# A change to a kernel

A Trainium2 kernel in raw Bass. Each change is traced through the code before it is run; then its result is given, and at the end why.

## The inputs

From the reference program:

~~~python
D_MODEL = 2048
BATCH = 1
SEQ = 256
DEPTH = 1
HEAD_DIM = 128
MOBA_HEADS = 8
MOBA_BLOCK = 256
MOBA_TOPK = 3
DSA_HEADS = 8
IDX_HEADS = 16
IDX_DIM = 64
DSA_TOPK_MAX = 256
D_FF = 4 * D_MODEL
ROPE_THETA = 10000.0
Q_CHUNK = 32
RMS_EPS = 1e-6
MOBA_W = MOBA_HEADS * HEAD_DIM
DSA_W = DSA_HEADS * HEAD_DIM
IN_SIZES = (3 * MOBA_W, 3 * DSA_W, IDX_HEADS * IDX_DIM, IDX_DIM, IDX_HEADS, D_MODEL, D_MODEL)
D_IN = 3 * MOBA_W + 3 * DSA_W + IDX_HEADS * IDX_DIM + IDX_DIM + IDX_HEADS + 2 * D_MODEL
MIX_WIDTH = D_MODEL
DSWA_HEADS = (MIX_WIDTH // 2) // HEAD_DIM
DSWA_CONFIGS = ((128, 1), (512, 4), (2048, 16))
ROT_DIM = HEAD_DIM // 4
ROPE_THETA_2 = 500000.0
MLA_HEADS = (MIX_WIDTH // 2) // HEAD_DIM
Q_LORA_RANK = 512
KV_LORA_RANK = 512
QK_NOPE_DIM = 128
QK_ROPE_DIM = 64
V_HEAD_DIM = 128
D_FF_2 = 4 * D_MODEL
Q_BLOCK = 128
NORM_EPS = 1e-6
NEG_INF = -1e30
A_WIDTH = DSWA_HEADS * HEAD_DIM
IN_COLS = 3 * A_WIDTH + Q_LORA_RANK + KV_LORA_RANK + QK_ROPE_DIM
def setup_inputs(seed=0):
    out = dict(first_inputs(seed))
    for name, value in second_inputs(seed + 1).items():
        if name != "x":
            out[name + "_2"] = value
    return out
def setup_inputs(seed=0):
    import zlib
    import numpy as np
    out = dict(_drawn_inputs(seed))
    spreads = {}
    factors = {'g_pre_mix': 2.67,
     'g_post_mix': 4.01,
     'g_pre_ffn': 6.216,
     'g_post_ffn': 5.18,
     'q_latent_norm_2': 8.0,
     'kv_latent_norm_2': 2.726,
     'norm_attn_post_2': 4.732,
     'norm_mlp_pre_2': 4.114,
     'norm_mlp_post_2': 4.998}
    for name, (base, spread) in spreads.items():
        noise = np.random.default_rng([zlib.crc32(name.encode()), seed]).standard_normal(out[name].shape)
        drawn = base * np.exp(spread * noise) if base else spread * noise
        out[name] = __import__('jax').numpy.asarray(drawn.astype(out[name].dtype))
    for name, factor in factors.items():
        out[name] = (out[name] * factor).astype(out[name].dtype)
    return out
~~~

## The kernel

This version passes the check below. Parts that the changes do not touch are left out, as marked.

~~~python
from collections import deque
from contextlib import ExitStack
import numpy as np
import concourse.bass as bass
from concourse import mybir
ALU = mybir.AluOpType
ACT = mybir.ActivationFunctionType
F32 = mybir.dt.float32
F32R = mybir.dt.float32r
I32 = mybir.dt.int32
AX_X = mybir.AxisListType.X
D = 2048
# ... lines 13 to 17 left out
SCALE = 128.0 ** -0.5
MLA_SCALE = 192.0 ** -0.5
# ... lines 20 to 28 left out
C_ID, C_COS, C_SIN, C_ICOS, C_ISIN, C_FREQ, C_N = 0, 128, 256, 512, 576, 704, 752
# ... lines 30 to 48 left out
X_TILES = [(k, min(2, k1 - k)) for k0, k1 in zip(PHASES, PHASES[1:]) for k in range(k0, k1, 2)]
# ... lines 50 to 59 left out
def slab_chunks(name):
    _, _, width, k0, k1 = SLABS[name]
# ... lines 62 to 64 left out
    pieces = [list(range(k, min(k + per, k1))) for k in range(k0, k1, per)]
    return [pieces[i:i + 2] for i in range(0, len(pieces), 2)]
def plan():
# ... lines 68 to 93 left out
    ada = [("a", c, j) for c in (3 * D, 3 * D + 1024, 2 * D, 2 * D + 1024, 4 * D, 4 * D + 1024) for j in range(8)]
# ... lines 95 to 101 left out
    kind, name, i = event
# ... lines 103 to 105 left out
        k0, k1 = PHASES[name:name + 2]
# ... lines 107 to 117 left out
        free = [i for i in last if i < RAW or n < until[5 if i >= 5 else 3]]
# ... lines 119 to 123 left out
class Signal:
    counting = True
    def __init__(self, sem):
        self.sem, self.n, self.at = sem, 0, {}
    def tick(self, *keys):
        self.n += 1
        for k in keys:
            assert self.at.get(k, self.n) == self.n, k
            self.at[k] = self.n
        return self.sem, 1
    def __call__(self, key):
        return self.sem, 1 if Signal.counting else self.at[key]
class Tally:
    def op(self, *args, **kw):
        return self
    matmul = transpose = activation = op
    tensor_tensor = tensor_scalar = scalar_tensor_tensor = tensor_copy = tensor_reduce = op
# ... lines 141 to 146 stand in the diff
    def wait_ge(self, sem, value):
        if self.seen.get(sem, 0) < value:
            self.seen[sem] = value
            self.eng.wait_ge(sem, value)
# ... lines 151 to 174 left out
    kind = task[0]
# ... lines 176 to 182 left out
def work_order():
    events = plan()
    items, pieces, parts = [], [], {}
    side, held, pending, tiles = deque(), deque(), [], deque()
    at = {"pos": 0, "ring": 0, "done": None}
    slots = [None] * RING
    def add(*item):
        items.append(item)
    def later(*task):
        side.append([task, 0])
    def steps(k=1):
        while k > 0 and side:
            task, i = side[0]
            if i == segments(task):
                side.popleft()
                continue
            side[0][1] += 1
            add("seg", task, i)
            k -= 1
    def finish(*task):
        while any(t == task for t, _ in side):
            steps(1)
# ... lines 205 to 211 stand in the diff
        if room is None:
            slot, before = at["ring"] % RING, slots[at["ring"] % RING]
            slots[slot] = len(pieces)
            at["ring"] += 1
# ... lines 216 to 222 stand in the diff
    def split(n, room=None):
        if n < len(events) and events[n][0] == "g" and n not in parts:
            for j in range(len(slab_chunks(events[n][1])[events[n][2]])):
                split_piece(n, j, room and room[j])
    def ada(n):
        add("ada", n)
        return [n] if events[n][2] == {"s": 15, "p": 3, "a": 7}[events[n][0]] else []
    def colsum(n):
# ... lines 231 to 239 left out
    def products():
        while held:
            add("product", held.popleft())
    def evac(name, t, b):
# ... lines 244 to 250 left out
    def run(name, rate=1, head=None, tail=None, room=None, begin=0):
        i, total = begin, len(slab_chunks(name))
        width = SLABS[name][2]
        while i < total:
# ... lines 255 to 257 left out
            hooks = {(0, nb - 1): lambda: steps(max(1, rate // 2))}
            many = 1
            if head is not None and i == 0:
                many, hooks = 3, head
            if tail is not None and i == total - 3:
                many, hooks = 3, tail
# ... lines 264 to 295 left out
            else:
                for t in range(2):
                    for b in range(nb):
                        cut, between = hooks.get((t, b, "within"), (0, None))
                        if cut:
                            add("bank", name, ps[:cut], t, b, i == 0, False)
                            between()
# ... lines 303 to 309 stand in the diff
            for m in due:
                colsum(m)
            pending.extend(sums)
            if hooks is head:
                split(nx)
# ... lines 315 to 405 stand in the diff
            for s in range(2):
                if g == 0 and s == 0:
                    after(c, f"{f}u00")
                    if c in LATE:
                        add("spread")
                    add("row", f, 0)
                else:
                    run(f"{f}u{g}{s}")
                if not tall(f"{f}u{g}{s}"):
                    later("gm", f, g, s)
            for s in range(2):
# ... lines 417 to 424 stand in the diff
    def first_sums(*ns):
        for n in ns:
            ada(n)
            add("rowvec", n)
            if n == 0:
                add("xnorm")
# ... lines 431 to 476 left out
    run("ya0")
    later("mix", 0)
    run("ga1")
    finish("mix", 0)
    run("ya1")
    add("row", "mix", 1)
# ... lines 483 to 489 stand in the diff
    later("latents")
    run("kr2")
    run("q2")
    finish("latents")
# ... lines 494 to 501 left out
    run("v2")
    later("attention", "D")
    add("row", "att", 0)
    for s in range(2):
# ... lines 506 to 512 stand in the diff
    add("total2", 3, 1)
    update(3, 1, 0, 4)
# ... lines 515 to 520 stand in the diff
    def sb(name, shape, dt=F32):
        return ctx.enter_context(nc.sbuf_tensor(name, shape, dt))
    def sem(name):
        return ctx.enter_context(nc.semaphore(f"s_{name}"))
# ... lines 525 to 529 left out
    with ExitStack() as early:
        raw += [early.enter_context(nc.sbuf_tensor(f"raw{RAW + i}", [128, 2048], F32)) for i in range(RAW_EARLY)]
    U = sb("U", [128, 16, 2, 256], F32R)
    wh = [sb(f"wh{i}", [128, 1024], F32R) for i in range(RING)]
    wl = [sb(f"wl{i}", [128, 1024], F32R) for i in range(RING)]
# ... lines 535 to 541 stand in the diff
    CAUS = sb("CAUS", [128, 384])
    DB = sb("DB", [128, 384])
    QKT = sb("QKT", [128, 512])
    RT = sb("RT", [128, 512])
    TMP = sb("TMP", [128, 512])
# ... lines 547 to 553 left out
    RS = sb("RS", [128, 8])
# ... lines 555 to 559 left out
    RN = sb("RN", [128, 2])
    bank = [ctx.enter_context(nc.psum_tensor(f"ps{i}", [128, 512], F32)) for i in range(8)]
# ... lines 562 to 567 left out
    colsum, rowvec = signal("colsum"), signal("rowvec")
    hi, evac_a, high, scaled = signal("hi"), signal("evac_a"), signal("high"), signal("scaled")
    copied, expd, root, squared = signal("copied"), signal("expd"), signal("root"), signal("squared")
    silu_exp, xq, sine, tail_sq = signal("silu_exp"), signal("xq"), signal("sine"), signal("tail_sq")
    xnorm_v, affine_v = signal("xnorm_v"), signal("affine_v")
    lo, acc, summed, mods = signal("lo"), signal("acc"), signal("summed"), signal("mods")
    evac_v, halves, roped, stat = signal("evac_v"), signal("halves"), signal("roped"), signal("stat")
    maxed, recip, prob, picked = signal("maxed"), signal("recip"), signal("prob"), signal("picked")
    weighed, silu, angle, product = signal("weighed"), signal("silu"), signal("angle"), signal("product")
    mixed, xnew, rowed, affine = signal("mixed"), signal("xnew"), signal("rowed"), signal("affine")
    diagonal, across, spread = signal("diagonal"), signal("across"), signal("spread")
    idn = CT[:, C_ID:C_ID + 128]
    events, items, pieces = work_order()
# ... lines 581 to 588 left out
    def Mu(u, n, pat=None, **kw):
        v = M[:, u * 1024:(u + n) * 1024]
        return v.rearrange(pat, **kw) if pat else v
    def m2(u):
        return Mu(u, 2, "p (t n) -> p t n", t=2)
    def m4(u):
        return Mu(u, 4, "p (t n) -> p t n", t=2)
# ... lines 596 to 624 left out
        kind = stage(name)
        if kind == "down":
            return b == 0 and (name[:2] == "ob" or name[2] == "0")
        return kind in ("first", "gate", "up") or (kind == "m" and b == 0)
# ... lines 629 to 663 left out
    def att_ready(A):
# ... lines 665 to 668 left out
        if A == "M":
            return [(roped, ("uq", 1)), *in_m("uq0"), *in_m("uq1"), *in_m("ukv0"), *in_m("ukv1")]
        return [(roped, ("q2", 1)), (roped, ("k2", 1)), *in_m("q2"), *in_m("k2"), *in_m("v2")]
# ... lines 672 to 683 stand in the diff
    def cl_scale(c, k):
        if c == 0:
            return AV[:, 3, k:k + 1]
# ... lines 687 to 693 stand in the diff
    def turn_place(task, seg):
        kind = task[0]
        if kind == "turnx":
            k, nk = X_TILES[task[1]]
            return task, 5 + task[1] % 2, k, HT[:, k:k + nk]
# ... lines 699 to 707 left out
        k0, _, j = REST[seg]
        return (*task, seg), 4 + j // 2, k0 + j, HT[:, k0 + j:k0 + j + 2]
    def turn_keys(task, seg):
        kind, k = task[0], turn_place(task, seg)[2]
# ... lines 712 to 720 left out
    def arrived(n):
        i, turn, _ = place[n]
# ... lines 723 to 728 left out
        kind, q, _ = events[n]
        return {"p": 256, "a": 1024}.get(kind) or 256 * (PHASES[q + 1] - PHASES[q])
    def mods_key(n):
        kind, c, _ = events[n]
# ... lines 733 to 735 left out
    def x_part(p, t):
        k, nk = X_TILES[p]
# ... lines 738 to 740 left out
    def sync(e):
        e.dma_start(VT[:, :], vecs).then_inc(vec_in, 16)
        for t in range(2):
            e.dma_start(X[:, t, :], x_in[0, 128 * t:128 * t + 128, :]).then_inc(x_landed[t], 16)
# ... lines 745 to 753 left out
        for t in range(2):
            for half in range(2):
                a = slice(1024 * half, 1024 * half + 1024)
                e.wait_ge(*xnew((3, t, 2 * half + 1)))
                e.dma_start(view[:, t, a], X[:, t, a]).then_inc(stored, 16)
        e.wait_ge(stored, 64)
    def gpsimd(e):
# ... lines 761 to 764 left out
        e.wait_ge(*halves(("o", "B", 7)))
        e.dma_start(DB[:, :], masks[1]).then_inc(ln_in, 16)
        e.wait_ge(*halves(("o", "A", 7)))
        e.dma_start(Mu(4, 2), rows[R_GT1].partition_broadcast(128)).then_inc(row_in[R_GT1], 16)
        for t in range(2):
            for b in range(2):
                e.wait_ge(*evac_v(("ya1", t, b)))
        e.dma_start(Mu(6, 2), rows[R_GPM].partition_broadcast(128)).then_inc(row_in[R_GPM], 16)
# ... lines 773 to 778 stand in the diff
        e.wait_ge(*product(("oa1", 1, 1)))
        e.dma_start(Mu(4, 2), rows[R_NMP].partition_broadcast(128)).then_inc(row_in[R_NMP], 16)
    def tensor(e):
        free = {b: () for b in range(8)}
        def bank_mm(name, ps, t, b, first, last):
# ... lines 784 to 789 left out
            for p in ps:
                H, L = piece_memory(p)
                ks = pieces[p]["ks"]
                for j, k in enumerate(ks):
# ... lines 794 to 798 left out
                    e.wait_ge(*halves(ready))
                    e.wait_ge(*hi(p))
                    e.matmul(o, ah, H[:, c:c + bw], start=k == k0, stop=False)
                    e.matmul(o, al, H[:, c:c + bw], start=False, stop=False)
                    e.wait_ge(*lo(p))
# ... lines 804 to 858 left out
        def column_sums(n):
# ... lines 860 to 888 left out
        def pair(task, seg, src, ready):
            key, b, k, _ = turn_place(task, seg)
            for s, q in free[b]:
                e.wait_ge(*s(q))
            for i in range(2):
                for t in range(2):
                    s, q = ready(t, k + i)
                    e.wait_ge(*s(q))
                    ins = e.transpose(bank[b][:, 256 * i + 128 * t:256 * i + 128 * t + 128], src(t, k + i), idn)
            ins.then_inc(*turned.tick(key))
            if task[0] in ("gm", "mix"):
                free[b] = [(halves, turn_keys(task, seg)[-1])]
            else:
                free[b] = [(scaled, (*task, seg))]
# ... lines 903 to 920 left out
        def turn_mix(task, seg):
            s = task[1]
            pair(task, seg, lambda t, k: m4(8)[:, t, 1024 * s + 128 * k:1024 * s + 128 * k + 128],
                 lambda t, k: (mixed, (s, t, k // 4)))
        def turn_latents(task, seg):
            if seg:
                pair(task, seg, lambda t, k: m2(4)[:, t, 128 * k:128 * k + 128],
# ... lines 928 to 943 stand in the diff
            for s, k in free[7]:
                e.wait_ge(*s(k))
            e.wait_ge(ones_set, 1)
            e.wait_ge(*diagonal(1))
            ins = e.matmul(bank[7][:, 0:256], ONES[:, :], DIAG, start=True, stop=True)
            ins.then_inc(*across.tick("g"))
            free[7] = [(spread, "g")]
        def thin_turned(name, w):
            for s, k in free[7]:
                e.wait_ge(*s(k))
            e.wait_ge(*evac_a((name, 0, 0)))
# ... lines 955 to 995 left out
        def attention(task, seg):
# ... lines 997 to 1048 left out
            if 0 <= h < 8:
# ... lines 1050 to 1059 left out
                if rope_key:
                    for s, k in free[7]:
                        e.wait_ge(*s(k))
                    for t in range(2):
                        ins = e.transpose(bank[7][0:64, 256 + 128 * t:384 + 128 * t], uq(t)[:, h, 128:192], idn)
                    ins.then_inc(*turned.tick(("qr", A, h)))
                    free7.append((copied, ("qr", A, h)))
            if free7:
# ... lines 1068 to 1074 stand in the diff
                thin(*what)
            elif kind == "tile":
                tile(*what)
            elif kind == "colsum":
                column_sums(*what)
# ... lines 1080 to 1089 left out
    def scalar(e):
        tmp = [None]
        ztile = [None] * 4
        def split(p):
            n, before = pieces[p]["n"], pieces[p]["before"]
            H, _ = piece_memory(p)
            c, w = pieces[p]["c"], pieces[p]["w"]
            e.wait_ge(*arrived(n))
            if before is not None:
                e.wait_ge(*gemm(("piece", before)))
            e.activation(H, raw[place[n][0]][:, c:c + w], ACT.Copy).then_inc(*hi.tick(p))
        def x_norm():
# ... lines 1102 to 1111 left out
        def float_out(task, seg, scale, shift):
# ... lines 1113 to 1116 left out
            nk = X_TILES[task[1]][1] if task[0] == "turnx" else 2
            for i in range(nk):
                kw = dict(scale=scale(k + i))
# ... lines 1120 to 1127 left out
        def x_turn(p):
            k, nk = X_TILES[p]
# ... lines 1130 to 1132 left out
            for t in range(2):
                e.activation(x_part(p, t), X[:, t, 128 * k:128 * k + 128 * nk], ACT.Identity,
                             scale=RS[:, t:t + 1]).then_inc(*xq.tick((p, t)))
# ... lines 1136 to 1153 left out
        def turn_const(task, seg):
            key, b, _, d = turn_place(task, seg)
            e.wait_ge(*turned(key))
            e.activation(d[:, :, 0, :], bank[b][:, :].rearrange("p (k n) -> p k n", k=2), ACT.Copy,
                         scale=1.0 if task[0] == "gm" else 0.5).then_inc(*high.tick(key))
        def turn_latents(task, seg):
# ... lines 1160 to 1167 left out
            e.wait_ge(*stat("lat"))
            e.activation(RS[:, 0:4], RS[:, 0:4], ACT.Sqrt).then_inc(*root.tick("lat"))
            e.wait_ge(*stat("rlat"))
            for t in range(2):
                for i in range(2):
                    a = m2(4)[:, t, 512 * i:512 * i + 512]
                    e.activation(a, a, ACT.Identity,
                                 scale=RS[:, 2 * t + i:2 * t + i + 1]).then_inc(*affine.tick(("lat", t, i)))
# ... lines 1176 to 1218 stand in the diff
                e.wait_ge(*xnew((c, t, 3)))
                if t:
                    e.wait_ge(*tail_sq((c, 0, 3)))
                e.activation(Mu(0, 2), X[:, t, :], ACT.Square,
                             accum_out=SS[:, 8 + 4 * t:9 + 4 * t]).then_inc(*tail_sq.tick((c, t, 3)))
            e.wait_ge(*stat(("n", c)))
            e.activation(RN[:, :], RN[:, :], ACT.Sqrt).then_inc(*root.tick(("n", c)))
# ... lines 1226 to 1234 stand in the diff
        def rotary(task, seg):
            if seg in (1, 3):
                dst = M[:, 4384:4480] if seg == 1 else ROT[:, 0:96]
                e.wait_ge(*angle((seg, "clip")))
                e.activation(dst, M[:, 4288:4384], ACT.Sin).then_inc(*sine.tick(seg))
        def ki(task, seg):
# ... lines 1241 to 1243 left out
            for t in range(2):
                p = bank[7][:, 128 * t:128 * t + 80]
                e.activation(KI[:, t, 0:64], p[:, 0:64], ACT.Copy).then_inc(*copied.tick(("ki", t)))
                ins = e.activation(WI[:, t, :], p[:, 64:80], ACT.Copy, scale=IDX_SCALE)
                ins.then_inc(*copied.tick(("thin", "kiwi") if t else ("wi", t)))
        def kr(task, seg):
            if seg == 0:
                e.wait_ge(*turned(("thin", "kr2")))
                e.wait_ge(*stat(("rn", 1)))
                for t in range(2):
                    e.activation(KI[:, t, 0:64], bank[7][:, 128 * t:128 * t + 64], ACT.Identity,
                                 scale=RN[:, t:t + 1]).then_inc(*copied.tick(("thin", "kr2") if t else ("kr2", 0)))
        def index(task, seg):
            if seg == 1:
                e.wait_ge(*turned("ik"))
                e.activation(QKT[:, 256:512], bank[7][:, 0:256], ACT.Copy).then_inc(*copied.tick("ik"))
# ... lines 1260 to 1330 left out
        def evac(name, t, b):
# ... lines 1332 to 1353 left out
            if kind == "gate":
# ... lines 1355 to 1357 left out
                e.activation(m2(6)[:, t, 512 * b:512 * b + 512], p, ACT.Tanh,
                             scale=0.5).then_inc(*evac_a.tick((name, t, b)))
            elif kind == "up":
                dst = m2(2 * int(name[3]))[:, t, 512 * b:512 * b + 512]
                kw = {}
                if late_factor(name):
                    e.wait_ge(*stat(("rn", late_factor(name))))
                    kw = dict(scale=RN[:, t:t + 1])
                e.activation(dst, p, ACT.Relu, **kw).then_inc(*evac_a.tick((name, t, b)))
            elif kind == "down":
                e.activation(y_dst(int(name[-1]), t, b), p, ACT.Copy).then_inc(*evac_a.tick((name, t, b)))
            else:
                kw = {}
                if late_factor(name):
                    e.wait_ge(*stat(("rn", late_factor(name))))
                    kw = dict(scale=RN[:, t:t + 1])
                e.activation(m_dst(name, t, b, bw), p, ACT.Identity if kw else ACT.Copy,
                             **kw).then_inc(*evac_a.tick((name, t, b)))
        def thin(name, ps):
# ... lines 1377 to 1380 left out
            e.activation(PB[0:w, 0:256], bank[0][0:w, 0:256], ACT.Copy).then_inc(*evac_a.tick((name, 0, 0)))
        def tile_out(name, i):
            key, z, d = tile_place(name, i)
            e.wait_ge(*gemm((name, i)))
            if ztile[i % 4] is not None:
                e.wait_ge(*halves(ztile[i % 4]))
            ztile[i % 4] = key
            e.activation(z, bank[i % 4][:, 256:512], ACT.Copy).then_inc(*evac_a.tick((name, i)))
            e.wait_ge(*evac_v((name, i, "u")))
            e.activation(d[:, 0, :], z, ACT.Copy).then_inc(*high.tick(key))
        def mark_tmp(task, seg):
            name = "kr" if task[0] == "kr" else task[1]
            tmp[0] = roped, (name, seg)
        tasks = {"turnx": turn_x, "gm": turn_const, "mix": turn_const, "latents": turn_latents, "rest": turn_rest,
                 "ki": ki, "kr": kr, "index": index, "attention": attention, "rot": rotary, "rope": mark_tmp}
# ... lines 1396 to 1403 stand in the diff
            elif kind == "evac":
                evac(*what)
                if stage(what[0]) == "branch" and what[0][:2] == "ya":
                    tmp[0] = mixed, (int(what[0][2]), what[1], what[2])
            elif kind == "thin":
# ... lines 1409 to 1435 left out
    def vector(e):
        tmp = [None]
        freed = [None]
        def split(p):
            n = pieces[p]["n"]
            H, L = piece_memory(p)
            c, w = pieces[p]["c"], pieces[p]["w"]
            e.wait_ge(*hi(p))
            e.tensor_tensor(L, raw[place[n][0]][:, c:c + w], H.bitcast(F32), ALU.subtract).then_inc(*lo.tick(p))
        def ada(n):
# ... lines 1446 to 1475 left out
        def column_sums(n):
            kind, col, _ = events[n]
# ... lines 1478 to 1499 left out
        def x_norm():
# ... lines 1501 to 1504 left out
        def low_out(task, seg):
            key, _, _, d = turn_place(task, seg)
            nk = X_TILES[task[1]][1] if task[0] == "turnx" else 2
            f = TMP[:, 0:256 * nk].rearrange("p (k n) -> p k n", k=nk)
            e.wait_ge(*high(key))
            e.tensor_tensor(d[:, :, 1, :], f, d[:, :, 0, :].bitcast(F32),
                            ALU.subtract).then_inc(*halves.tick(*turn_keys(task, seg)))
            tmp[0] = halves, turn_keys(task, seg)[-1]
        def x_halves(p):
            key, b, k, d = turn_place(("turnx", p), 0)
            e.wait_ge(*high((key, 1)))
            e.wait_ge(*tmp[0][0](tmp[0][1]))
            for i in range(2):
                f = TMP[:, 256 * i:256 * i + 256]
                e.tensor_scalar(f, bank[b][:, 256 * i:256 * i + 256], AV[:, 1, k + i:k + i + 1], AV[:, 0, k + i:k + i + 1],
                                ALU.mult, ALU.add).then_inc(*affine_v.tick((p, i)))
                e.wait_ge(*affine_v((p, i)))
                e.tensor_tensor(d[:, i, 1, :], f, d[:, i, 0, :].bitcast(F32),
                                ALU.subtract).then_inc(*halves.tick(*turn_keys(key, 0)[2 * i:2 * i + 2]))
            tmp[0] = halves, turn_keys(key, 0)[-1]
        def turn_const(task, seg):
            key, b, _, d = turn_place(task, seg)
            e.wait_ge(*high(key))
            e.scalar_tensor_tensor(d[:, :, 1, :], bank[b][:, :].rearrange("p (k n) -> p k n", k=2),
                                   1.0 if task[0] == "gm" else 0.5, d[:, :, 0, :].bitcast(F32), ALU.mult,
                                   ALU.subtract).then_inc(*halves.tick(*turn_keys(task, seg)))
        def turn_latents(task, seg):
            if seg:
                low_out(task, seg)
                return
            e.wait_ge(*squared(("lat", 1, 1)))
# ... lines 1536 to 1548 stand in the diff
            t, h = seg // (heads // step), step * (seg % (heads // step))
            v = z(t)[:, h:h + step, :]
            f = TMP[:, 0:step * 2 * half].rearrange("p (h d) -> p h d", h=step)
            if tmp[0] is not None:
                e.wait_ge(*tmp[0][0](tmp[0][1]))
            for i in range(2):
                x2 = v[:, :, (1 - i) * half:(2 - i) * half]
                sv = sin(t)[:, i * half:(i + 1) * half].unsqueeze(1).to_broadcast([128, step, half])
                e.tensor_tensor(f[:, :, i * half:(i + 1) * half], x2, sv, ALU.mult).then_inc(*roped.tick((name, seg, i)))
# ... lines 1558 to 1560 left out
            e.tensor_tensor(x1, x1, cv, ALU.mult).then_inc(*roped.tick((name, seg, 2)))
# ... lines 1562 to 1670 left out
                e.tensor_scalar(S, S, SENT, -NEG, ALU.is_equal, ALU.mult).then_inc(*picked.tick("is"))
# ... lines 1672 to 1675 left out
        def attention(task, seg):
            A = task[1]
            step = seg - 2 if A == "M" else seg - 1
            scale = MLA_SCALE if A == "M" else SCALE
# ... lines 1680 to 1723 left out
        def product_of(key):
# ... lines 1725 to 1727 left out
        def evac(name, t, b):
# ... lines 1729 to 1794 left out
        def total(c, t):
            e.wait_ge(*squared((products_of(c)[1], t, 1)))
            e.tensor_reduce(RS[:, 2 + t:3 + t], SS[:, 4 * t:4 * t + 4], AX_X, ALU.add).then_inc(*stat.tick(("sum", c, t)))
            e.wait_ge(*stat(("sum", c, t)))
            mean(RS[:, 4 + t:5 + t], RS[:, 2 + t:3 + t], D, ("tot", c, t))
        def total_end(c, t):
            e.wait_ge(*root(("tot", c, t)))
            e.reciprocal(RS[:, 4 + t:5 + t], RS[:, 4 + t:5 + t]).then_inc(*stat.tick(("ry", c, t)))
        def update(c, t, i):
            a = slice(512 * i, 512 * i + 512)
            e.wait_ge(*stat(("ry", c, t)))
            e.wait_ge(*product((products_of(c)[i // 2], t, i % 2)))
            e.scalar_tensor_tensor(X[:, t, a], m4(UY[c])[:, t, a], RS[:, 4 + t:5 + t], X[:, t, a], ALU.mult,
                                   ALU.add).then_inc(*xnew.tick((c, t, i)))
        def factor(c):
# ... lines 1810 to 1812 left out
            e.reciprocal(RN[:, :], RN[:, :]).then_inc(*stat.tick(("rn", c)))
        def spread_factors():
            e.wait_ge(const_in, 16)
            for t in range(2):
                e.tensor_scalar(DIAG[:, 128 * t:128 * t + 128], idn, RN[:, t:t + 1], None,
                                ALU.mult).then_inc(*diagonal.tick(t))
            e.wait_ge(*across("g"))
            e.tensor_copy(RB, bank[7][:, 0:256]).then_inc(*spread.tick("g"))
        def norm(c, t):
            e.wait_ge(*tail_sq((c, t, 3)))
            e.tensor_reduce(RS[:, 6 + t:7 + t], SS[:, 8 + 4 * t:12 + 4 * t], AX_X, ALU.add).then_inc(*stat.tick(("nsum", c, t)))
            e.wait_ge(*stat(("nsum", c, t)))
# ... lines 1825 to 1842 stand in the diff
        e.wait_ge(*silu_exp("c"))
        e.tensor_scalar(TMP[:, 0:16], TMP[:, 0:16], 1.0, None, ALU.add).then_inc(*silu.tick(0))
        e.wait_ge(*silu(0))
        e.reciprocal(TMP[:, 0:16], TMP[:, 0:16]).then_inc(*silu.tick(1))
# ... lines 1847 to 1859 stand in the diff
                stages[kind](*what)
    Signal.counting = True
# ... lines 1862 to 1904 left out
def kernel(**inputs):
# ... lines 1906 to 1916 left out
    parts = []
# ... lines 1918 to 1932 left out
~~~

## The check

Each version is built for the chip and then run in the instruction-level simulator with its race detector on. The run must end, and the outputs must be finite and agree with the reference within bounds. A version can fail by a data race, a semaphore race, a deadlock, NaN or inf, wrong values, a read of memory that it has not written, or a refusal by the build. The simulator fills memory that was never written with NaN and refuses most reads of bytes that still belong to an earlier tile.

## Change 1, to the kernel above

~~~diff
--- before.py
+++ after.py
@@ -141,6 +141,12 @@
     tensor_tensor_reduce = reciprocal = max = match_replace = memset = dma_start = then_inc = op
     def wait_ge(self, sem, value):
         return None
+def work_of(items, engine):
+    for item in items:
+        if item[0] not in ("PE", "ACT", "DVE"):
+            yield item
+        elif item[0] == engine:
+            yield item[1:]
 class Unmet:
     def __init__(self, eng):
         self.eng, self.seen = eng, {}
@@ -205,7 +211,7 @@
     def drain():
         while side:
             steps(1)
-    def split_piece(n, j, room=None, kind="split"):
+    def split_piece(n, j, room=None, only=()):
         _, name, i = events[n]
         width = 128 if tall(name) else SLABS[name][2]
         chunk = slab_chunks(name)[i]
@@ -216,7 +222,7 @@
         else:
             slot, before = room, at["done"]
         parts.setdefault(n, []).append(len(pieces))
-        add(kind, len(pieces))
+        add(*only, "split", len(pieces))
         pieces.append({"n": n, "ks": chunk[j], "width": width, "w": width * len(chunk[j]),
                        "c": sum(width * len(q) for q in chunk[:j]), "slot": slot, "before": before,
                        "last": j == len(chunk) - 1})
@@ -303,7 +309,9 @@
                         add("bank", name, ps[cut:], t, b, i == 0 and not cut, i + many == total)
                         if (t, b) == (1, nb - 1):
                             at["done"] = ps[-1]
-                        if i + many == total:
+                        if (t, b, "out") in hooks:
+                            hooks[t, b, "out"]()
+                        elif i + many == total:
                             evac(name, t, b)
                         if (t, b) in hooks:
                             hooks[t, b]()
@@ -315,91 +323,91 @@
             if hooks is not tail:
                 steps(rate // 2)
             i += many
-    def tail_hooks(c):
+    def turn(c, t, k0):
+        add("turn", c, t, k0)
+        add("high", c, t, k0)
+        add("low", c, t, k0)
+    def tail_hooks(c, name):
         def early():
+            products()
             split(at["pos"], [("HT", 1, 0), ("HT", 1, 1)])
-        def first():
+        def second_early():
+            split(at["pos"] + 1, EARLY_ROOM[c])
+        def last_first():
             add("total", c, 0)
             products()
             add("total2", c, 0)
             update(c, 0, 0, 4)
-        def norm():
-            add("norm", c, 0)
-            products()
-        def second_early():
-            products()
-            split(at["pos"] + 1, [("M", 1, 0), ("M", 3, 0) if c == 1 else ("U", 1, 0)])
-        def first_late():
+        def first():
             add("total", c, 0)
             add("total2", c, 0)
-            update(c, 0, 0, 2)
+            update(c, 0, 0, 4 if c == 0 else 2)
+        def norm():
+            add("ACT", "evac", name, 1, 0)
+            add("norm", c, 0)
+            add("DVE", "evac", name, 1, 0)
         def within():
-            add("turn", c, 0, 0)
-            add("high", c, 0, 0)
-            add("low", c, 0, 0)
-            for j in range(2):
-                split_piece(at["pos"] + 2, j, kind="hi")
+            if c == 0:
+                split_piece(at["pos"] + 2, 0, only=("ACT",))
+            turn(c, 0, 0)
+            if c == 0:
+                add("ACT", "evac", name, 1, 1)
+            turn(c, 0, 2)
+            if c in LATE:
+                for j in range(2):
+                    split_piece(at["pos"] + 2, j, only=("ACT",))
+        def out():
+            add("DVE", "total", c, 1)
+            add("DVE", "evac", name, 1, 1)
+        hooks = {"begin": early, (0, 0): second_early, (0, 1): first}
         if c == 3:
-            return {(0, 1): first}
+            return {(0, 1): last_first}
         if c in LATE:
-            return {"begin": early, (0, 0): second_early, (0, 1): first_late, (1, 0): lambda: update(c, 0, 2, 4),
-                    (1, 1, "within"): (2, within)}
-        return {(0, 0): early, (0, 1): first, (1, 0): norm}
+            return {**hooks, (1, 0): lambda: update(c, 0, 2, 4), (1, 1, "within"): (2 if c == 1 else 3, within)}
+        return {**hooks, (1, 0, "out"): norm, (1, 1, "within"): (5, within), (1, 1, "out"): out}
     def update(c, t, i0, i1):
         for i in range(i0, i1):
             add("update", c, t, i)
-    def after_late(c, name):
+    def after(c, name):
         n = at["pos"]
-        lows = parts[n + 2]
         def second():
-            for k0 in (0, 4):
-                add("turn", c, 1, k0)
-                add("high", c, 1, k0)
-                add("low", c, 1, k0)
+            for k0 in (0, 2, 4):
+                turn(c, 1, k0)
+        def normed_second():
+            add("norm", c, 1)
         def products_in():
             products()
             update(c, 1, 2, 4)
+            split(n + 3)
         def factors():
             steps(1)
             add("factor", c)
-        add("lo", lows[0])
-        add("turn", c, 0, 4)
-        add("high", c, 0, 4)
-        add("total", c, 1)
-        add("low", c, 0, 4)
-        add("lo", lows[1])
-        add("total2", c, 1)
-        update(c, 1, 0, 2)
+        if c in LATE:
+            lows = parts[n + 2]
+            add("DVE", "split", lows[0])
+            add("PE", "turn", c, 0, 4)
+            add("ACT", "turn", c, 0, 4)
+            add("ACT", "high", c, 0, 4)
+            add("total", c, 1)
+            add("DVE", "low", c, 0, 4)
+            add("DVE", "split", lows[1])
+            add("total2", c, 1)
+            update(c, 1, 0, 2)
+            head = {(0, 1, "within"): (3, second), (0, 1): products_in, (1, 0): factors}
+        else:
+            add("PE", "turn", c, 0, 4)
+            add("ACT", "turn", c, 0, 4)
+            add("ACT", "high", c, 0, 4)
+            add("ACT", "total", c, 1)
+            add("DVE", "split", parts[n + 2][0])
+            add("DVE", "low", c, 0, 4)
+            add("total2", c, 1)
+            split_piece(n + 2, 1)
+            update(c, 1, 0, 4)
+            add("norm", c, 1)
+            head = {(0, 1): second, (1, 0): lambda: (steps(1), split(n + 3))}
         side.appendleft([("rest", c), 0])
-        run(name, head={(0, 1, "within"): (3, second), (0, 1): products_in, (1, 0): factors})
-        finish("rest", c)
-    def after(c, name):
-        if c in LATE:
-            after_late(c, name)
-            return
-        n = at["pos"]
-        def second():
-            for k0 in (0, 4):
-                add("turn", c, 1, k0)
-                add("high", c, 1, k0)
-                add("low", c, 1, k0)
-        add("turn", c, 0, 0)
-        add("turn", c, 0, 4)
-        add("high", c, 0, 0)
-        add("total", c, 1)
-        products()
-        add("total2", c, 1)
-        add("low", c, 0, 0)
-        add("high", c, 0, 4)
-        split_piece(n + 1, 0)
-        add("low", c, 0, 4)
-        split_piece(n + 1, 1)
-        update(c, 1, 0, 4)
-        add("norm", c, 1)
-        products()
-        split(n + 2)
-        side.appendleft([("rest", c), 0])
-        run(name, head={(0, 0): second, (1, 0): lambda: steps(1)})
+        run(name, head=head)
         finish("rest", c)
     def ffn(f, c):
         for g in range(4):
@@ -417,8 +425,8 @@
                 hooks = None
                 if (g, s) == (3, 1):
                     drain()
-                    hooks = tail_hooks(1 if f == "f" else 3)
-                run(f"{f}d{g}{s}", tail=hooks, room=[("M", 0, 0) if f == "f" else ("HT", 0, 0), ("HT", 0, 1)])
+                    hooks = tail_hooks(1 if f == "f" else 3, f"{f}d31")
+                run(f"{f}d{g}{s}", tail=hooks, room=[("M", 0) if f == "f" else ("HT", 0, 0), ("HT", 0, 1)])
             if g == 1 and f == "f":
                 add("row", f, 1)
                 later("srow", f)
@@ -483,7 +491,7 @@
     later("mix", 1)
     later("srow", "mix")
     run("wo0")
-    run("wo1", tail=tail_hooks(0), room=[("U", 0, 0), ("U", 0, 1)])
+    run("wo1", tail=tail_hooks(0, "wo1"), room=[("U", 0, 0), ("U", 0, 1)])
     drain()
     ffn("f", 0)
     after(1, "c2")
@@ -506,7 +514,7 @@
         run(f"ob{s}", 2)
     finish("attention", "D")
     for s in range(2):
-        run(f"oa{s}", tail=tail_hooks(2) if s else None, room=[("M", 0, 0), ("HT", 0, 1)])
+        run(f"oa{s}", tail=tail_hooks(2, "oa1") if s else None, room=[("M", 0), ("HT", 0, 1)])
     ffn("g", 2)
     add("total", 3, 1)
     products()
@@ -515,6 +523,7 @@
     assert at["pos"] == len(events) and not side
     return events, items, pieces
 LATE = (1, 2)
+EARLY_ROOM = ([("M", 3), ("M", 5)], [("M", 1), ("M", 3)], [("M", 1), ("U", 1, 0)])
 PRODUCTS = {"fd30": (1, 0), "fd31": (1, 1), "oa0": (2, 0), "oa1": (2, 1), "gd30": (3, 0), "gd31": (3, 1)}
 def build(nc, stream, vecs, rows, consts, masks, x_in, pos_in, out):
     ctx = ExitStack()
@@ -535,7 +544,7 @@
     HT = sb("HT", [128, 16, 2, 256], F32R)
     X = sb("X", [128, 2, D])
     with ExitStack() as early:
-        MR = early.enter_context(nc.sbuf_tensor("MR", [128, 8 * 1024], F32R))
+        MR = early.enter_context(nc.sbuf_tensor("MR", [128, 12 * 1024], F32R))
     M = sb("M", [128, 12 * 1024])
     VT = sb("VT", [128, V_N])
     CT = sb("CT", [128, C_N])
@@ -672,12 +681,12 @@
     HALF = ((0, 128), (128, 384))
     REST = ((6, 2, 0), (8, 4, 0), (8, 4, 2), (12, 4, 0), (12, 4, 2))
     UY = (0, 8, 8, 8)
-    def xn(c):
-        return X if c in LATE else m4(8 - UY[c])
+    def xn(c, t):
+        return X[:, t, :] if c in LATE else Mu(0 if t else 8, 2)
     def ready_to_turn(c, t, i):
         if c in LATE:
             return xnew, (c, t, i)
-        return (affine if t == 0 else xnorm_v), ("n", c, t, i)
+        return (affine if t == 0 and i > 1 else xnorm_v), ("n", c, t, i)
     def late_factor(name):
         return 1 if name in ("c2", "kr2", "q2", "k2", "v2") else 2 if name[:2] == "gu" else None
     RB, DIAG = ACC[:, 0:256], ACC[:, 256:512]
@@ -687,7 +696,7 @@
         v = V_NATT if c == 1 else V_NMLP
         return VT[:, v + k:v + k + 1]
     def cl_float(t, k0):
-        return {(0, 0): TMP[:, :], (0, 4): RT[:, 0:256], (1, 0): QKT[:, :], (1, 4): RT[:, 256:512]}[t, k0]
+        return RT[:, 256 * t:256 * t + 256] if k0 == 4 else (TMP, QKT)[t][:, 128 * k0:128 * k0 + 256]
     def tile_place(name, i):
         k = 8 * int(name[3]) + i
         return ("u", name[0], int(name[2]), k), M[:, 2048 + 256 * (i % 4):2304 + 256 * (i % 4)], U[:, k]
@@ -773,6 +782,7 @@
         e.wait_ge(*product(("wo1", 1, 1)))
         e.dma_start(Mu(4, 2), rows[R_GT2].partition_broadcast(128)).then_inc(row_in[R_GT2], 16)
         e.wait_ge(*rowed("mix"))
+        e.wait_ge(*evac_a(("fu00", 0, 0)))
         e.dma_start(Mu(6, 2), rows[R_GPF].partition_broadcast(128)).then_inc(row_in[R_GPF], 16)
         e.wait_ge(*halves(("o", "M", 7)))
         e.dma_start(Mu(6, 2), rows[R_NAP].partition_broadcast(128)).then_inc(row_in[R_NAP], 16)
@@ -928,16 +938,17 @@
                      lambda t, k: (affine, ("lat", t, k // 4)))
         def turn_rest(task, seg):
             c = task[1]
-            pair(task, seg, lambda t, k: xn(c)[:, t, 128 * k:128 * k + 128], lambda t, k: ready_to_turn(c, t, k // 4))
+            pair(task, seg, lambda t, k: xn(c, t)[:, 128 * k:128 * k + 128], lambda t, k: ready_to_turn(c, t, k // 4))
         def turn(c, t, k0):
-            b, nk = (4 + t, 4) if k0 == 0 else (6 + t, 2)
-            for s, k in free[b]:
-                e.wait_ge(*s(k))
-            for k in range(nk):
-                s, q = ready_to_turn(c, t, k0 // 4)
-                e.wait_ge(*s(q))
-                a = 128 * (k0 + k)
-                ins = e.transpose(bank[b][:, 128 * k:128 * k + 128], xn(c)[:, t, a:a + 128], idn)
+            b = 4 + t if k0 < 4 else 6 + t
+            if k0 != 2:
+                for s, k in free[b]:
+                    e.wait_ge(*s(k))
+            s, q = ready_to_turn(c, t, k0 // 4)
+            e.wait_ge(*s(q))
+            for k in range(k0, k0 + 2):
+                col = 128 * (k % 4)
+                ins = e.transpose(bank[b][:, col:col + 128], xn(c, t)[:, 128 * k:128 * k + 128], idn)
             ins.then_inc(*turned.tick(("cl", c, t, k0)))
             free[b] = [(scaled, ("cl", c, t, k0))]
         def spread_factors():
@@ -1068,7 +1079,7 @@
                 free[7] = free7
         tasks = {"turnx": turn_x, "gm": turn_u, "mix": turn_mix, "latents": turn_latents, "rest": turn_rest, "ki": ki,
                  "kr": kr, "index": index, "attention": attention}
-        for kind, *what in items:
+        for kind, *what in work_of(items, "PE"):
             if kind == "bank":
                 bank_mm(*what)
             elif kind == "thin":
@@ -1176,43 +1187,42 @@
         def normed(c, i):
             a = slice(512 * i, 512 * i + 512)
             e.wait_ge(*stat(("rn", c, 0)))
-            e.activation(xn(c)[:, 0, a], X[:, 0, a], ACT.Identity, scale=RS[:, 0:1]).then_inc(*affine.tick(("n", c, 0, i)))
+            e.activation(xn(c, 0)[:, a], X[:, 0, a], ACT.Identity, scale=RS[:, 0:1]).then_inc(*affine.tick(("n", c, 0, i)))
         def turn_rest(task, seg):
             c = task[1]
             if seg in (0, 1) and c not in LATE:
                 normed(c, seg + 2)
             float_out(task, seg, lambda k: cl_scale(c, k), (lambda k: AV[:, 2, k:k + 1]) if c == 0 else None)
         def turn(c, t, k0):
-            b, nk = (4 + t, 4) if k0 == 0 else (6 + t, 2)
+            b = 4 + t if k0 < 4 else 6 + t
             f = cl_float(t, k0)
             e.wait_ge(*turned(("cl", c, t, k0)))
             if (t, k0) == (0, 0) and tmp[0] is not None:
                 e.wait_ge(*tmp[0][0](tmp[0][1]))
             if k0 == 0 and t == 1:
                 e.wait_ge(squared.sem, squared.n)
-            if k0:
+            if k0 == 4:
                 e.wait_ge(*picked("db"))
             if c:
                 e.wait_ge(*halves(("h", c, k0, t)))
-            for k in range(nk):
+            for k in range(2):
                 kw = dict(scale=cl_scale(c, k0 + k))
                 if c == 0:
                     kw["bias"] = AV[:, 2, k0 + k:k0 + k + 1]
-                a = slice(128 * k, 128 * k + 128)
-                ins = e.activation(f[:, a], bank[b][:, a], ACT.Identity, **kw)
-                ins.then_inc(*scaled.tick(("cl", c, t, k0) if k == nk - 1 else ("cl", c, t, k0, k)))
-            if (t, k0) == (0, 0):
-                tmp[0] = halves, ("h", c + 1, 0, 0)
+                col = 128 * ((k0 + k) % 4)
+                ins = e.activation(f[:, 128 * k:128 * k + 128], bank[b][:, col:col + 128], ACT.Identity, **kw)
+                ins.then_inc(*scaled.tick(("cl", c, t, k0) if k else ("cl", c, t, k0, 0)))
+            if (t, k0) == (0, 2):
+                tmp[0] = halves, ("h", c + 1, 2, 0)
         def higher(c, t, k0):
-            nk = 4 if k0 == 0 else 2
             e.wait_ge(*scaled(("cl", c, t, k0)))
-            f = cl_float(t, k0).rearrange("p (k n) -> p k n", k=nk)
-            e.activation(HT[:, k0:k0 + nk, 0, 128 * t:128 * t + 128], f, ACT.Copy).then_inc(*high.tick(("cl", c, t, k0)))
+            f = cl_float(t, k0).rearrange("p (k n) -> p k n", k=2)
+            e.activation(HT[:, k0:k0 + 2, 0, 128 * t:128 * t + 128], f, ACT.Copy).then_inc(*high.tick(("cl", c, t, k0)))
         def update(c, t, i):
             a = slice(512 * i, 512 * i + 512)
             if c == 0:
                 e.wait_ge(*xnew((c, t, i)))
-                e.activation(xn(c)[:, t, a], X[:, t, a], ACT.Square,
+                e.activation(xn(c, t)[:, a], X[:, t, a], ACT.Square,
                              accum_out=SS[:, 8 + 4 * t + i:9 + 4 * t + i]).then_inc(*tail_sq.tick((c, t, i)))
         def factor(c):
             for t in range(2):
@@ -1226,9 +1236,6 @@
         def norm(c, t):
             e.wait_ge(*stat(("n", c, t)))
             e.activation(RS[:, t:t + 1], RS[:, t:t + 1], ACT.Sqrt).then_inc(*root.tick(("n", c, t)))
-            if t == 0:
-                normed(c, 0)
-                normed(c, 1)
         def total(c, t):
             e.wait_ge(*stat(("tot", c, t)))
             e.activation(RS[:, 4 + t:5 + t], RS[:, 4 + t:5 + t], ACT.Sqrt).then_inc(*root.tick(("tot", c, t)))
@@ -1396,8 +1403,8 @@
         e.wait_ge(vec_in, 16)
         e.activation(TMP[:, 0:16], VT[:, V_C:V_C + 16], ACT.Exp, scale=-1.0).then_inc(*silu_exp.tick("c"))
         tmp[0] = silu, "c"
-        for kind, *what in items:
-            if kind in ("split", "hi"):
+        for kind, *what in work_of(items, "ACT"):
+            if kind == "split":
                 split(*what)
             elif kind == "factor":
                 factor(*what)
@@ -1536,13 +1543,13 @@
             mean(RS[:, 0:4], SS[:, 0:4], 512, "lat")
             e.wait_ge(*root("lat"))
             e.reciprocal(RS[:, 0:4], RS[:, 0:4]).then_inc(*stat.tick("rlat"))
-        def normed(c, i):
+        def normed(c, t, i):
             a = slice(512 * i, 512 * i + 512)
-            e.wait_ge(*stat(("rn", c, 1)))
-            e.tensor_scalar(xn(c)[:, 1, a], X[:, 1, a], RS[:, 1:2], None, ALU.mult).then_inc(*xnorm_v.tick(("n", c, 1, i)))
+            e.wait_ge(*stat(("rn", c, t)))
+            e.tensor_scalar(xn(c, t)[:, a], X[:, t, a], RS[:, t:t + 1], None, ALU.mult).then_inc(*xnorm_v.tick(("n", c, t, i)))
         def turn_rest(task, seg):
             if seg in (0, 1) and task[1] not in LATE:
-                normed(task[1], seg + 2)
+                normed(task[1], 1, seg + 2)
             low_out(task, seg)
         def rope_part(name, z, heads, half, cos, sin, seg):
             step = max(1, min(heads, 256 // half))
@@ -1825,18 +1832,16 @@
             mean(RS[:, t:t + 1], RS[:, 6 + t:7 + t], D, ("n", c, t))
             e.wait_ge(*root(("n", c, t)))
             e.reciprocal(RS[:, t:t + 1], RS[:, t:t + 1]).then_inc(*stat.tick(("rn", c, t)))
-            if t:
-                normed(c, 0)
-                normed(c, 1)
+            for i in range(2):
+                normed(c, t, i)
         def low(c, t, k0):
-            nk = 4 if k0 == 0 else 2
-            d, k = slice(128 * t, 128 * t + 128), slice(k0, k0 + nk)
-            f = cl_float(t, k0).rearrange("p (k n) -> p k n", k=nk)
+            d, k = slice(128 * t, 128 * t + 128), slice(k0, k0 + 2)
+            f = cl_float(t, k0).rearrange("p (k n) -> p k n", k=2)
             e.wait_ge(*high(("cl", c, t, k0)))
             e.tensor_tensor(HT[:, k, 1, d], f, HT[:, k, 0, d].bitcast(F32),
-                            ALU.subtract).then_inc(*halves.tick(*[("h", c + 1, k0 + j, t) for j in range(nk)]))
-            if (t, k0) == (0, 0):
-                tmp[0] = halves, ("h", c + 1, 0, 0)
+                            ALU.subtract).then_inc(*halves.tick(*[("h", c + 1, k0 + j, t) for j in range(2)]))
+            if (t, k0) == (0, 2):
+                tmp[0] = halves, ("h", c + 1, 2, 0)
         row_sums = {"mix": max(n for n, ev in enumerate(events) if ev[0] == "a" and ev[1] // D == 2),
                     "f": max(n for n, ev in enumerate(events) if ev[0] == "a" and ev[1] // D == 5)}
         c = VT[:, V_C:V_C + 16]
@@ -1847,13 +1852,13 @@
         e.wait_ge(*silu(1))
         e.tensor_tensor(c, c, TMP[:, 0:16], ALU.mult).then_inc(*silu.tick("c"))
         tmp[0] = silu, "c"
-        stages = {"split": split, "lo": split, "factor": factor, "spread": lambda: spread_factors(), "ada": ada, "colsum": column_sums, "xnorm": x_norm, "evac": evac, "product": product_of,
+        stages = {"split": split, "factor": factor, "spread": lambda: spread_factors(), "ada": ada, "colsum": column_sums, "xnorm": x_norm, "evac": evac, "product": product_of,
                   "total": total, "total2": total_end, "update": update, "norm": norm, "low": low, "xhalves": x_halves, "tileout": tile_out,
                   "tilelow": tile_low}
         tasks = {"turnx": low_out, "gm": turn_const, "mix": turn_const, "latents": turn_latents, "rest": turn_rest,
                  "ki": ki, "kr": kr, "index": index, "attention": attention, "rot": rotary, "rope": rope,
                  "srow": scale_row}
-        for kind, *what in items:
+        for kind, *what in work_of(items, "DVE"):
             if kind == "seg":
                 tasks[what[0][0]](*what)
             elif kind in stages:
~~~

### Trace

**Step 1. Hunks in order.**
- `work_of` filters items by an engine prefix. `split_piece` takes `only` in place of `kind`.
- `run` gains `(t, b, "out")` hooks that replace `evac`.
- `turn` now works in k-pairs 0, 2, 4. `tail_hooks`, `after` and `EARLY_ROOM` are rebuilt, and c=0 pieces go to `("M", 3)` and `("M", 5)`.
- The rooms for `d31` and `oa1` become `("M", 0)`. `MR` grows to 12*1024 columns.
- `xn(c, t)` moves t=1 of c=0 to `Mu(0, 2)`. DVE now norms t=0, i=0,1. `cl_float` is cut into pairs.
- gpsimd adds a wait on `evac_a(("fu00", 0, 0))`.
- PE `turn` uses bank 4+t for k0 0 and 2, and bank 6+t for k0 4. It skips the `free[b]` waits when k0 is 2.
- ACT `turn`/`higher`, DVE `low`/`norm`, and the three engine loops follow.

**Step 2. Item filter.** `add("ACT", "evac", name, 1, 0)` gives ("ACT","evac",...), and `item[1:]` restores the plain form. Unprefixed items reach all three engines. Kinds "hi" and "lo" are no longer emitted, so dropping them from the loops is consistent.

**Step 3. Room tuples.** `piece_memory` is left out and unchanged, so whether it takes a two-element room cannot be read. The old largest index 3 with 8 units, and the new 5 with 12 units, both fit units 2u and 2u+1. On that reading M3 is units 6,7 and M5 is units 10,11. `M` already has 12*1024 columns. `MR` sits in an `early` context like the raw overlay, so the new extent matches M's own size.

**Step 4. Does M3 or M5 collide for c=0?** y of c=0 is `m4(0)`, units 0 to 3, and the gate row is `Mu(4, 2)`. Units 10,11 formerly held normalised t=1, now at units 0,1. Units 6,7 receive R_GPF by DMA. The M3 piece belongs to fu00's second chunk. `evac` comes only when `i + many == total`, so `evac_a(("fu00", 0, 0))` follows matmuls of the last chunk. The Trainium skill's TensorE page says matmuls start and complete in program order, so every bank's use of the second chunk has ended. The added gpsimd wait closes it.

**Step 5. Does xn(0, 1) in units 0,1 damage y of t=0?** ACT's square there waits `xnew((c, t, i))` with t=1. That semaphore counts past all four t=0 updates, the only listed readers of y t=0 left. DVE `norm` then waits `tail_sq((c, t, 3))`. At the other end, fu00's Relu writes `m2(0)`, which is units 0,1. Rest segments run as follows: seg 0 at the head's (1, 0), then one per chunk, so seg 4 is issued during the second-last chunk. Its transposes precede the last chunk's matmuls on PE, and the Relu follows those. No overlap remains.

**Step 6. Do the bypassed evacs lose products?** The "out" hooks emit the evac items directly and skip the Python `evac`, lines 244 to 250 of which are unseen. `PRODUCTS` names fd, oa and gd but not wo, and `first` issues all four c=0 updates with no `products()`. That fits wo products made in the DVE evac itself. The body is not printed, so no fault is claimed.

**Step 7. Can the c=0 order lock?** ACT runs turn(0,0), high(0,0), evac(1,1), turn(0,2). DVE runs low(0,0), low(0,2), total(0,1), evac(1,1). ACT's evac needs PE's remaining wo1 piece. PE reaches it after both turns, and the k0=2 turn waits only `xnorm_v(("n", 0, 0, 0))`, produced by DVE `norm` earlier. DVE total needs `squared` from ACT's evac. A cycle would need ACT's evac to wait on DVE's; those lines are left out. No cycle is visible.

**Step 8. Float scratch.** Pairs (0,0) and (0,2) take TMP columns 0:256 and 256:512; t=1 takes the same ranges of QKT. The TMP record moves to `("h", c + 1, 2, 0)`, which `low` ticks for k 2,3. `halves` counts in DVE order, so that key also covers pair 0. The keys agree.

**Step 9. Is bank 4 + t still kept to one engine at a time?** Before, four transposes filled bank 4, the last ticked `turned`, and only then did ACT read it. Now `turn(c, 0, 0)` on PE writes `bank[4][:, 0:256]` and ticks `("cl", c, 0, 0)`. In `within` the next PE item is `turn(c, 0, 2)`. It has `b = 4`, `col` = 256 and 384, and its only guards are:

`if k0 != 2:` (the free waits, skipped)
`s, q = ready_to_turn(c, t, k0 // 4)`, with 2 // 4 = 0.

That second key is the one pair 0 already waited for. PE therefore writes bank 4 columns 256:512 at once. Meanwhile ACT, released by `e.wait_ge(*turned(("cl", c, t, k0)))`, runs `e.activation(..., bank[b][:, col:col + 128], ...)` on bank 4 columns 0:256. Both cover partitions 0 to 127.

**Step 10. Does anything order these two?** The order needed is ACT's `scaled(("cl", c, 0, 0))` before PE's second pair, or PE's second `turned` before ACT's first read. PE does not wait on the former. Of PE's turns ACT's first read waits only for `turned` of k0=0, which counts the first pair alone. For c=0, ACT's evac(1,1) stands after that read and orders nothing for it. The bytes are disjoint, but the Trainium skill's PSUM page says a TensorE write with a ScalarE read in one bank and quadrant raises a collision even at disjoint columns, and that guarding is by bank, not address.

**Step 11. How often?** The pattern is in `within` for c = 0, 1, 2 on bank 4. `second` repeats it on bank 5 through `for k0 in (0, 2, 4)`. A slow ACT could miss the PE write on one schedule, yet no wait orders them. Elsewhere `pair` waits on `free[b]` before rewriting a bank, so this is a new unordered pair.

**Step 12. Other places.** For c=0, `split_piece(at["pos"] + 2, 0, only=("ACT",))` has no event-kind guard. The event order is in unprinted lines, so this stays open. The k0=4 turn still waits on `free[6 + t]`.

**Step 13. Weighing.** Steps 4, 5 and 8 close. Steps 3, 6, 7 and 12 rest on unseen lines. The strongest printed fault is the missing wait between ACT's read of the first pair and PE's write of the second in one PSUM bank, first met at wo1's tail. The forecast is a data race reported as a PSUM bank conflict. The doubt is whether the detector judges by bank or by bytes.

Verdict before the run: it fails with a data race (chance of passing: 40 in 100).

### Result

The version failed with a data race.

~~~text
PsumBankConflict: PSUM bank conflict (core 0): Activation READ(ps4) and the earlier PE WRITE(ps4) both use PSUM bank 4, partitions 0-31, and nothing orders them: the earlier instruction is PE instruction #3321 and engine Activation is only synchronized with PE instructions through #3319.
Prior Instruction I-13398 :  PE Matmult out=[dt.float32@ps4_set+384:[[512, 128], [1, 128]]] in=[dt.float32@CT_set:[[752, 128], [1, 128]], dt.float32@M_set+8576:[[12288, 128], [1, 128]]] start_tensor_calc=True stop_tensor_calc=True is_transpose=True tile_size=(128, 128) tile_position=(0, 0)  update:S[s_turned]++1
Current Instruction I-2253 : ACT Activation wait:S[s_mixed]>=8 out=[dt.float32@TMP_set:[[512, 128], [1, 128]]] in=[dt.float32@ps4_set:[[512, 128], [1, 128]], dt.float32@AV_set+32:[[64, 128], [1, 1]], dt.float32@AV_set+48:[[64, 128], [1, 1]], 0] func=ActivationFunctionType.Identity  update:S[s_scaled]++1
~~~

## Trying a fix

Steps 9 and 10 found this: PE instruction #3321 is the second pair's last transpose, at `ps4` offset 384, while Activation reads offset 0 synchronized only through #3319. `if k0 != 2:` skips the needed `scaled` wait; restoring it also mends bank 5.

~~~diff
--- before.py
+++ after.py
@@ -942,7 +942,6 @@
         def turn(c, t, k0):
             b = 4 + t if k0 < 4 else 6 + t
-            if k0 != 2:
-                for s, k in free[b]:
-                    e.wait_ge(*s(k))
+            for s, k in free[b]:
+                e.wait_ge(*s(k))
             s, q = ready_to_turn(c, t, k0 // 4)
             e.wait_ge(*s(q))
~~~

At k0 2, `free[b]` holds `scaled` of the same t's pair 0, ticked by ACT's last read, so both banks are ordered for every c. The new risk is a deadlock: at wo1's tail ACT splits a ring piece before that read. Its former slot holder is likely among the five pieces already multiplied. Left-out lines of the piece memory may still hide a second race, which is the larger doubt. Chance of passing: 70 in 100.

The patched version passed the check.

The run confirms that the restored wait clears the report and that no deadlock or second fault shows in the simulator; the patched version was not run on a chip. The patch cures the fault. It gives up the overlap of the second pair's transposes, and of PE's work behind them, with ACT's read of the first, in banks 4 and 5; the pairs stay. Bank 5 was not tested alone. The forecast's slot holder and second-race doubt were guesses at left-out lines.

## Why change 1 failed

The rule, from the message and the Trainium skill's PSUM page: two engines on one bank and quadrant need an order, disjoint columns or not. Before the change one `turned` tick followed all four transposes of bank 4 + t, and every turn waited on `free[b]` before it wrote.

By that page, a real overlap on chip raises `PSUM_COLLISION` and mostly corrupts the read. Whether a given run overlaps depends on timing; not run.

The trace in hindsight. The forecast was right. Steps 9 and 10 decided it. The result settles step 13's doubt: the checker judges by bank, since columns 384:512 and 0:128 are disjoint.

Step 1 overstates "The rooms for `d31` and `oa1` become `("M", 0)`": only the first of two rooms changes, and for d31 only when `f == "f"`; otherwise it stays `("HT", 0, 0)`.

Steps 3, 6, 7 and 12 rested on left-out lines, as they say. Step 4's "fu00's second chunk" and step 5's "second-last chunk" also lean on event order and chunk counts that are not printed. The patched version changes only the PE turn's wait (step 7's k0=2 turn now also waits for `scaled` of pair 0) and leaves the rest unchanged. Its pass answers the rest for the simulator only.

To carry over. When one group of transposes into a PSUM bank is cut into parts that signal separately, check that the later part's write and the other engine's read of the earlier part are ordered, by bank and quadrant: the write waits for the read, or the read waits for the later part's signal. Otherwise the parts need different banks or different quadrants.
